# A change to a kernel

A Trainium2 kernel in raw Bass. Each change is traced through the code before it is run; then its result is given, and at the end why.

## The inputs

From the reference program:

~~~python
D_MODEL = 1024
BATCH = 1
SEQ = 512
DEPTH = 1
DEC_BATCH = 8
DEC_SEQ = 8
PAST_LEN = 4096
PAGE_SIZE = 128
CONV_CH = D_MODEL // 2
CONV_WIDTH = 31
N_HEADS = 8
HEAD_DIM = (D_MODEL // 2) // N_HEADS
ATT_W = N_HEADS * HEAD_DIM
N_IDX_HEADS = 8
IDX_DIM = 64
IDX_TOPK_MAX = 256
Q_BLOCK = 128
N_GROUPS = 4
EXPERTS_PER_GROUP = 8
N_EXPERTS = N_GROUPS * EXPERTS_PER_GROUP
TOP_K_IN_GROUP = 2
D_EXPERT = D_MODEL // 4
PLE_DIM = 256
LN_EPS = 1e-5
DEEPNORM_ALPHA = (2.0 * DEPTH) ** 0.25
DEEPNORM_BETA = (8.0 * DEPTH) ** -0.25
IDX_SCALE = (N_IDX_HEADS * IDX_DIM) ** -0.5
IN_SIZES = (CONV_CH, CONV_CH, ATT_W, ATT_W, ATT_W, N_IDX_HEADS * IDX_DIM, IDX_DIM, N_IDX_HEADS, D_MODEL, D_MODEL)
IN_COLS = sum(IN_SIZES)
IN_SPLITS = tuple(int(c) for c in np.cumsum(IN_SIZES)[:-1])
kernel_name = 'hybrid_conv_dsa_hmoe_deepnorm_step'
~~~

The reference program's inputs, by name, type and shape:

~~~text
x_prompt: float32 [1, 512, 1024]
x_sample: float32 [8, 8, 1024]
cache_k: float32 [1, 320, 128, 8, 64]
cache_v: float32 [1, 320, 128, 8, 64]
cache_kidx: float32 [1, 320, 128, 64]
state_conv: float32 [1, 8, 30, 512]
page_table: int32 [8, 32]
p_prompt: float32 [1, 1, 512, 256]
p_sample: float32 [1, 8, 8, 256]
ln0_g: float32 [1024]
ln0_b: float32 [1024]
w_in: float32 [1, 1024, 5192]
b_gate: float32 [1, 2048]
conv_w: float32 [1, 31, 512]
conv_b: float32 [1, 512]
lnc_g: float32 [1, 512]
lnc_b: float32 [1, 512]
w_conv_out: float32 [1, 512, 1024]
w_attn_out: float32 [1, 512, 1024]
w_o: float32 [1, 1024, 1024]
ln1_g: float32 [1, 1024]
ln1_b: float32 [1, 1024]
w_rg: float32 [1, 1024, 4]
b_rg: float32 [1, 4]
w_re: float32 [1, 1024, 32]
b_re: float32 [1, 32]
w_eg: float32 [1, 32, 1024, 256]
w_eu: float32 [1, 32, 1024, 256]
w_ed: float32 [1, 32, 256, 1024]
w_pg: float32 [1, 1024, 1024]
w_pp: float32 [1, 256, 1024]
ln2_g: float32 [1, 1024]
ln2_b: float32 [1, 1024]
~~~

## The kernel

This version passes the check below. Parts that the changes do not touch are left out, as marked.

~~~python
from contextlib import ExitStack
import numpy as np
import concourse.bass as bass
from concourse import mybir
F32 = mybir.dt.float32
I32 = mybir.dt.int32
U32 = mybir.dt.uint32
ALU = mybir.AluOpType
ACT = mybir.ActivationFunctionType
AX = mybir.AxisListType
P = 128
D = 1024
KC = D // P
NP = 512
NB, NQ = 8, 8
NS = NB * NQ
N = NP + NS
HN = N // 2
PT = NP // P
TILES = [(t * P, P) for t in range(PT)] + [(NP, NS)]
NT = len(TILES)
H, HD = 8, 64
CC = H * HD // P
CW = 31
PRE = CW - 1
PAGES, PG, NPOOL = 32, 128, 320
# ... lines 27 to 40 left out
ASC = float(HD ** -0.5)
NEG = -3.0e38
TAKEN = -3.3e38
CUT = -3.2e38
FAR = -1.0e30
C_A, C_B, C_Q, C_K, C_V, C_QI, C_KI, C_GC, C_GA = 0, 512, 1024, 1536, 2048, 2560, 3072, 3144, 4168
GW = 256
# ... lines 48 to 54 stand in the diff
NBLK = NE + NOVER
XR = 6
YR = 4
EARLY = (NOVER + 1) // 2
# ... lines 59 to 73 left out
    kind, n = BLOCKS[p]
# ... lines 75 to 100 left out
    at, col, parts = 0, {}, []
# ... lines 102 to 106 left out
CONST, CCOL = constants()
# ... lines 108 to 113 left out
    kind, a = job[0], job[1:]
# ... lines 115 to 126 left out
    jobs = [("ncS",), ("ncP",)] + [("pi", t, h) for t in range(1, PT) for h in range(H)]
# ... lines 128 to 133 left out
    jobs = [job for gate in GATES[3:] for job in gate] + [("cv", 0), ("croot", 0)]
# ... lines 135 to 139 left out
def sample_jobs():
    def keys(g):
        return [("KQ" if g >= BY_VECTOR else "T", g, j) for j in range(GQ)] if g < NGR else []
    jobs = keys(0)
    for g in range(NGR):
        turned = keys(g + 1)
# ... lines 146 to 157 left out
def merged(lead, rng):
    streams = {"sample": sample_jobs(), "prompt": prompt_jobs(), "branch": branch_jobs()}
    jobs, vector_order, ring, slots = [], [], [], []
# ... lines 161 to 190 left out
        kind, a = job[0], job[1:]
        t = pe
        if kind not in MICRO and len(ring) >= RING:
            t = max(t, act_end[ring[-RING]])
        if kind in ("T", "KQ"):
# ... lines 196 to 242 left out
        kind, a = job[0], job[1:]
# ... lines 244 to 250 left out
        if kind not in MICRO:
            ring.append(job)
        ready = pe
        if kind in ("pi", "qk", "cbP", "cbS", "abP", "abT"):
# ... lines 255 to 258 left out
        if kind in ("pi", "qk", "pt"):
# ... lines 260 to 264 left out
        elif kind in SCALAR:
# ... lines 266 to 277 left out
        elif kind in ("cv", "croot", "cn"):
            settle(lambda j: j[0] == "conv")
            vector(({"cv": "cstat", "croot": "cnorm", "cn": "csilu"}[kind], a[0]), done)
        elif kind in ("cbP", "cbS", "abP", "abT"):
            vector(job, done)
        elif kind in ("QK", "PT", "PV"):
            ready = {"QK": pe, "PT": act_end.get(("EX", a[0])), "PV": pe}[kind]
            vector(({"QK": "max", "PT": "sum", "PV": "om"}[kind], a[0]), ready)
        if kind in ("QK", "PV") and a[0] + 1 < NGR:
# ... lines 287 to 289 left out
    while any(streams.values()):
        half = bool(jobs) and jobs[-1][0] == "qk" and jobs[-1][1] % 2 == 0
# ... lines 292 to 310 left out
        best = plan if best is None or plan[0] < best[0] else best
    return best[1:]
ATTENTION, VJOBS = interleaved()
WO_ORDER = (0, 3, 1, 2)
# ... lines 315 to 332 stand in the diff
            for c in range(2):
                jobs += [(kind + "P", g, c), (kind + "S", g, c)]
    for kind in "kq":
        for g in range(2):
            for c in range(2):
                jobs += [(kind + "P", g, c), (kind + "S", g, c)]
# ... lines 339 to 365 left out
def after(*job):
    return NUM[job] + 1
# ... lines 368 to 373 left out
TJOBS = list(TNUM)
LATE = {j: n for n, j in enumerate(j for j in TJOBS if j[0] in ("wo", "woS", "pg", "pgS", "pp"))}
TAKEN_AT = {}
for _j in TJOBS:
# ... lines 378 to 385 stand in the diff
           + [(g * GW, GW, ("cbP", g, 0), ("cbS", g, 1), "w_conv_out") for g in range(4)]
           + [(g * GW, 2 * GW, ("abP", g, 0), ("abP", g + 1, 1), "w_attn_out") for g in (0, 2)]
           + [(g * GW, GW, ("wo", g, 0), ("woS", WO_ORDER.index(g) // 2), "w_o") for g in range(3)]
           + [(g * GW, GW, ("pg", g, 0), ("pgS", g // 2), "w_pg") for g in range(4)]
           + [(g * GW, GW, ("pp", g, 0), ("pp", g, NT - 1), "w_pp") for g in range(4)])
WGROUPS.sort(key=lambda group: NUM[group[2]])
LAST_USE = [NUM[group[3]] for group in WGROUPS]
assert LAST_USE == sorted(LAST_USE)
# ... lines 394 to 405 stand in the diff
    return GROUP_OF[(kind.rstrip("PS"), job[1])]
CHUNKS = [(0, 80), (80, 160), (160, 224), (224, TOPS)]
MAP_AT = {1: 21, 2: 46}
CLEN = PRE + NP + NB * (PRE + NQ) - PRE
PRODUCTS = {}
_beside = RINGED[NUM[("bP", 1, 0)]:NUM[("offs",)]]
_pace = sum(cost(_j) for _j in _beside) / (PCONV * CW + 0.5)
_n, _due = 0, 0.0
for _j in _beside:
    _due += cost(_j) / _pace
    _take = min(int(_due), PCONV * CW - _n)
    PRODUCTS[_j] = range(_n, _n + _take)
    _n += _take
    _due -= _take
# ... lines 420 to 426 stand in the diff
    n = WSLOTS
    for k in range((NGR - BY_VECTOR) * GQ):
        g, j = divmod(k, GQ)
        at = place[("KQ", BY_VECTOR + g - 1, j)] if g else place[("QK", BY_VECTOR - 1)]
        while place[RINGED[LAST_USE[n - WSLOTS]]] < at:
# ... lines 432 to 438 left out
def program(nc, I, O, S):
    ctx = ExitStack()
    with ctx:
        KB = 256
        arena = ctx.enter_context(nc.sbuf_tensor("arena", [P, 207 * KB + 128], F32))
        top = [0]
        def view(at, shape):
            n = int(np.prod(shape))
            ap = arena[:, at:at + n]
            if len(shape) == 2:
                ap = ap.rearrange("p (a b) -> p a b", b=shape[1])
            elif len(shape) == 3:
                ap = ap.rearrange("p (a b c) -> p a b c", b=shape[1], c=shape[2])
            elif len(shape) == 4:
                ap = ap.rearrange("p (a b c d) -> p a b c d", b=shape[1], c=shape[2], d=shape[3])
            return ap
# ... lines 455 to 459 left out
        def sem(name):
            return ctx.enter_context(nc.semaphore(name))
        cst = take(CONST.shape[1])
        C = {k: cst[:, a:a + n] for k, (a, n) in CCOL.items()}
        ident = C["ident"]
# ... lines 465 to 471 left out
        hT = take(KC, N)
        wring = take(WSLOTS, KC, GW)
        x_at = top[0]
# ... lines 475 to 480 left out
        kiT = [take(4, PAGES, PG // 2), view(ki_at - 4 * PAGES * PG // 2, (4, PAGES, PG // 2))]
        assert ki_at - 4 * PAGES * PG // 2 >= x_at + 2 * P * HD // KXP
        q_at = top[0]
        qT = take(CC, N)
        kT = take(CC, N)
        vtok = take(NT, H * HD)
# ... lines 487 to 495 stand in the diff
        kiS = take(NS)
        kw = take(NT, 72)
        cvec = take(CC, 34)
        bgate = take(16)
        work_at = top[0]
# ... lines 501 to 505 left out
        scn = take(4)
        zsel = take(P)
        wcol = take(NB)
# ... lines 509 to 511 left out
        pti = take(PAGES).bitcast(I32)
        pgi = take(2).bitcast(I32)
        kxi = take(2, KXP).bitcast(I32)
# ... lines 515 to 519 left out
        psm = take(KEYS)
        ptm = take(3, P)
        score = take(NP)
        half_offs = take(2, 2, NS).bitcast(I32)
# ... lines 524 to 530 stand in the diff
        kq = view(work_at + GQ * H * HD + 4 * H * HD, (2, 2, GQ, H))
        knew = view(b_end - CC * NS, (CC, NS))
        om = qiS.rearrange("p b h q -> p (b h q)")
        osum = score
        newsel = view(work_at, (NQ, TOPS))
        pbias = [None] + [view(x_at + KC * N + at, (w,)) for at, w in ((0, 2 * P), (2 * P, 3 * P), (5 * P, 4 * P))]
        lst = view(rel_at, (8, TOPS))
# ... lines 538 to 553 left out
        def region(at, end):
            at = [at]
            def get(*shape):
                a = at[0]
                at[0] += int(np.prod(shape))
                assert at[0] <= end, (shape, at[0], end)
                return view(a, shape)
# ... lines 561 to 617 left out
        ytok = view(x_at, (NT, 2, D))
        assert x_at + NT * 2 * D <= ki_at
        spot = view(tbuf_at, (NT, 2, P))
        assert 6 * D <= 3 * KC * F + 3 * D
        def handed(job, width, rows):
            if job in LATE:
                half = LATE[job] % (2 * TR)
# ... lines 625 to 631 stand in the diff
        h_ready = sem("h_ready")
        var_ready = sem("var_ready")
        root_ready = sem("root_ready")
        h_out = [sem("h_out0"), sem("h_out1")]
        w_in_ = [sem(f"w_in{i}") for i in range(WSLOTS)]
        full = sem("full")
        drained = sem("drained")
        pages_in = sem("pages_in")
        kx_in = [sem(f"kx_in{i}") for i in range(KXS)]
        kxi_ready = sem("kxi_ready")
# ... lines 642 to 721 left out
        spread_ready = sem("spread_ready")
        deviation_ready = sem("deviation_ready")
        out_done = sem("out_done")
        passed = {e: sem(f"{e}_passed") for e in ("pool", "pe", "act", "dve", "sp")}
# ... lines 726 to 736 stand in the diff
                src = I["x_prompt"][at:at + rows, :] if t < PT else I["x_sample"]
                sp.dma_start(xt[0:rows, i % 2, :], src).then_inc(x_in[i % 2], 16)
            def load_w(n):
                if n >= WSLOTS:
                    sp.wait_ge(full, LAST_USE[n - WSLOTS] + 1)
                at, cols = WGROUPS[n][:2]
                if len(WGROUPS[n]) == 4:
                    src = I["w_in"].rearrange("(p k) c -> p k c", k=KC)
                elif WGROUPS[n][4] == "w_pg":
                    src = I["w_pg"].rearrange("(p k) c -> p k c", k=KC)
                else:
                    src = I[WGROUPS[n][4]].rearrange("(k p) c -> p k c", p=P)
                slot = wide_slot(n % WSLOTS) if cols > GW else wring[:, n % WSLOTS, 0:src.shape[1], 0:cols]
                sp.dma_start(slot, src[:, :, at:at + cols]).then_inc(w_in_[n % WSLOTS], 16)
            def load_expert(e):
                s = e % 3
                sp.dma_start(eset[s][:, 0:2 * KC * F], I["w_gu"][e * P:(e + 1) * P, :]).then_inc(up_in[s], 16)
# ... lines 754 to 765 stand in the diff
            def load_queries(k):
                n = BY_VECTOR * GQ + k
                if k == 0:
                    sp.wait_ge(q_out, 16)
# ... lines 770 to 772 left out
                sp.dma_start(qb[:, k % GQ, :], S["q"][n:n + 1, :].to_broadcast([P, H * HD])).then_inc(qb_in[k % GQ], 16)
            for n in range(WSLOTS, len(WGROUPS)):
                for k in QUERIES_BEFORE[n]:
                    load_queries(k)
                if WGROUPS[n][2] == ("wo", 0, 0):
                    sp.wait_ge(full, after("cbS", 3, 1))
                    sp.dma_start(ptok, I["p_prompt"].rearrange("(t p) c -> p t c", p=P)).then_inc(p_in, 16)
                    sp.dma_start(ptoks[0:NS], I["p_sample"]).then_inc(p_in, 16)
                if WGROUPS[n][2] == ("wo", 1, 0):
                    sp.wait_ge(pv_done, NGR)
                    sp.dma_start(wo3, I["w_o"].rearrange("(k p) c -> p k c", p=P)[:, :, 3 * GW:]).then_inc(wo3_in, 16)
                    for i in range(2):
                        sp.wait_ge(h_out[i], 16 * (3 - i))
                    for t, (at, rows) in enumerate(TILES):
                        sp.dma_start(hres[0:rows, t, :], S["h"][at:at + rows, :]).then_inc(hres_in, 16)
                if WGROUPS[n][2] == ("pg", 0, 0):
                    sp.wait_ge(taken, TAKEN_AT[("abP", 3, 1)])
                    sp.wait_ge(st_out, 32 * NT)
                    sp.dma_start(lng1, I["ln1_g"].rearrange("(a d) -> a d", a=1).to_broadcast([P, D])).then_inc(ln_in, 16)
                    sp.dma_start(lnb1, I["ln1_b"].rearrange("(a d) -> a d", a=1).to_broadcast([P, D])).then_inc(ln_in, 16)
                    sp.dma_start(wr, I["w_r"].rearrange("(p k) c -> p k c", k=KC)).then_inc(wr_in, 16)
                    sp.dma_start(br, I["b_r"].rearrange("(a d) -> a d", a=1).to_broadcast([P, NG + NE])).then_inc(wr_in, 16)
                    sp.dma_start(pairid, I["pairid"]).then_inc(wr_in, 16)
                    for t in range(PT - 1):
                        sp.wait_ge(x1_ready, t + 1)
                        sp.dma_start(S["x1"][t * P:t * P + P, :], hres[:, t, :]).then_inc(x1_out, 16)
                    for m in range(n, n + WSLOTS):
                        load_w(m)
                    for t in range(PT - 1, NT):
                        at, rows = TILES[t]
                        sp.wait_ge(x1_ready, t + 1)
                        sp.dma_start(S["x1"][at:at + rows, :], hres[0:rows, t, :]).then_inc(x1_out, 16)
                    sp.wait_ge(full, after("woS", 1))
                    for e in range(3):
                        load_expert(e)
                    sp.dma_start(lng1, I["ln2_g"].rearrange("(a d) -> a d", a=1).to_broadcast([P, D])).then_inc(ln2_in, 16)
                    sp.dma_start(lnb1, I["ln2_b"].rearrange("(a d) -> a d", a=1).to_broadcast([P, D])).then_inc(ln2_in, 16)
# ... lines 810 to 814 left out
            def load_y(t):
                at, rows = TILES[t]
                sp.dma_start(ytok[0:rows, t].rearrange("p j d -> p (j d)"),
                             S["ypair"].rearrange("(n j) d -> n (j d)", j=2)[at:at + rows, :]).then_inc(yt_in[t], 16)
# ... lines 819 to 829 left out
            sp.wait_ge(nc_out, 16 * (NB + 1))
            for t in range(2):
                sp.wait_ge(h_out[t], 16 * (3 - t))
            sp.wait_ge(kt_out[0], 48)
            sp.wait_ge(kt_out[1], 32)
        @block.gpsimd
# ... lines 836 to 850 stand in the diff
                    pl.indirect_dma_start(kx[m % KXS], None, src,
                                          bass.IndirectOffsetOnAxis(ap=kxi[:, i, j:j + 1], axis=0)
                                          ).then_inc(kx_in[m % KXS], 16)
            pl.wait_ge(full, after("sc", 1, 3, 3))
            nc.gpsimd.memset(gluP[:, :, 0:PRE], 0.0).then_inc(glu_ready, 1)
            pl.wait_ge(glu_ready, 1)
            def gated(c):
                pl.wait_ge(drained, after("aS", c // 2, c % 2))
# ... lines 859 to 861 left out
                nc.gpsimd.tensor_tensor(gluP[:, c, PRE:], gluP[:, c, PRE:], convo[:, c, 0:NP], ALU.mult).then_inc(glu_ready, 1)
                pl.wait_ge(glu_ready, 1 + 3 * c + 2)
                nc.gpsimd.tensor_copy(gluS[:, c, :, PRE:], gs[:, c, :].rearrange("p (b q) -> p b q", b=NB)).then_inc(glu_ready, 1)
            def physical_rows(i):
# ... lines 866 to 868 left out
                pl.wait_ge(page_ready, i + 1)
                n = 5 * i
                nc.gpsimd.tensor_tensor(hot, hot, ptf.unsqueeze(2).to_broadcast([P, PAGES, w]), ALU.mult).then_inc(hot_step, 1)
                half = PAGES // 2
                for j in range(4):
                    pl.wait_ge(hot_step, n + 1 + j)
                    nc.gpsimd.tensor_tensor(hot[:, 0:half], hot[:, 0:half], hot[:, half:2 * half], ALU.add).then_inc(hot_step, 1)
                    half //= 2
                pl.wait_ge(hot_step, n + 5)
                nc.gpsimd.tensor_tensor(lst[:, 2, c0:c1], hot[:, 0], hot[:, 1], ALU.add).then_inc(row_ready, 1)
            def conv(c):
                a = acc[:, c % 2]
                for w in range(1, CW):
# ... lines 882 to 886 left out
                    pl.wait_ge(prod_ready, c * CW + w + 1)
                    if w > 1:
                        pl.wait_ge(conv_add, k)
                    if w < CW - 1:
                        nc.gpsimd.tensor_tensor(a[:, 0:CLEN], a[:, 0:CLEN], p[:, 0:CLEN], ALU.add).then_inc(conv_add, 1)
                    else:
# ... lines 893 to 895 left out
                        nc.gpsimd.tensor_tensor(convo[:, c, 0:NP], a[:, 0:NP], p[:, 0:NP], ALU.add).then_inc(conv_add, 1)
# ... lines 897 to 904 left out
            pl.wait_ge(conv_ready, PCONV)
            pl.wait_ge(conv_add, PCONV * (CW - 1))
            pl.wait_ge(drained, after("offs"))
# ... lines 908 to 914 left out
            for g in range(NGR):
                if 0 < g <= BY_VECTOR:
                    pl.wait_ge(lg_full, g)
                for j in range(GQ):
                    if g > BY_VECTOR:
                        pl.wait_ge(kq_mul, (g - 1 - BY_VECTOR) * GQ + j + 1)
                    gather_half(g, j, 0, k_in)
                if g:
                    pl.wait_ge(pv_done, g)
                for j in range(GQ):
                    gather_half(g, j, 1, v_in)
            pl.wait_ge(wr_in, 48)
            pl.wait_ge(full, after("pT", NT - 1))
            nc.gpsimd.memset(xg, 0.0).then_inc(xg_clear, 1)
            pl.wait_ge(xg_clear, 1)
            pl.wait_ge(table_ready, 1)
            def load_over_up(k):
                if k >= 2:
                    pl.wait_ge(u_full, POS[("over", OVERS[k - 2])] + 1)
                elif k == 0:
                    pl.wait_ge(full, after("pp", 3, NT - 1))
# ... lines 936 to 938 left out
            def load_over_down(k):
                if k:
                    pl.wait_ge(y_full, POS[("over", OVERS[k - 1])] + 1)
# ... lines 942 to 944 left out
            def gather(p):
                if p >= XR:
                    pl.wait_ge(xt_full, p - XR + 1)
# ... lines 948 to 951 left out
            def scatter(p):
                i = block_id(p)
                pl.wait_ge(y_act, p + 1)
# ... lines 955 to 976 left out
        def _(pe):
# ... lines 978 to 988 left out
            def weights(c0, c1):
                return wring[:, group.slot, :, c0:c1]
            def feature_rows(out, w, a, b):
                for k in range(KC):
                    mm = nc.tensor.matmul(out, w[:, k], hT[:, k, a:b], start=(k == 0), stop=(k == KC - 1))
                return mm
# ... lines 995 to 999 left out
            def paired_rows(out, src, pair):
                for k in range(KC):
                    for half in range(2):
                        mm = nc.tensor.matmul(out[NS * half:NS * half + NS, 0:GW], src[:, k, NP:N], pair[half][:, k],
                                              start=(k == 0), stop=(k == KC - 1))
                return mm
            def slot_of(kind, g):
                return wring[:, GROUP_OF[(kind, g)] % WSLOTS, :, 0:GW]
            pairs = []
            def head_sums(c, b):
                pe.wait_ge(drained, after("sc", 1, c, b))
# ... lines 1011 to 1056 left out
            def turn_weights(g):
# ... lines 1058 to 1062 left out
                nc.tensor.transpose(PS[4 + m % 2][0:NS, 2 * P:3 * P], psm[:, 2 * P:KEYS], ident).then_inc(k_turned, 1)
# ... lines 1064 to 1080 left out
            for job in JOBS:
# ... lines 1082 to 1090 left out
                        values(*a)
                    elif kind == "OS":
                        own_rows(*a)
                    continue
# ... lines 1095 to 1101 stand in the diff
                    mm = nc.tensor.transpose(ps[:, 136:152], vec_rows[0:16, 1, 0:P], ident[0:16, 0:16])
                elif kind == "hT":
                    t, s = a
# ... lines 1105 to 1111 stand in the diff
                    mm = feature_rows(ps[:, 0:HN], weights(a[1] * P, a[1] * P + P), 0, HN)
                elif kind in ("gcS", "gaS"):
                    mm = feature_rows(ps[:, 0:HN], weights(a[1] * P, a[1] * P + P), HN, N)
                elif kind == "ncS":
                    pe.wait_ge(glu_ready, 1 + 3 * CC)
                    for c in range(CC):
                        mm = nc.tensor.transpose(ps[0:NS, c * P:(c + 1) * P], gs[:, c, :], ident)
# ... lines 1119 to 1145 left out
                elif kind == "pv":
                    t, h = divmod(a[0], H)
                    pe.wait_ge(drained, after("pt", a[0] + 1))
# ... lines 1149 to 1165 left out
                elif kind == "abS":
                    if a[0] == 0:
                        pe.wait_ge(drained, after("oT"))
# ... lines 1169 to 1173 left out
                elif kind == "abT":
                    pe.wait_ge(drained, after("abS", a[0]))
                    for j in range(2):
                        mm = nc.tensor.transpose(ps[:, j * P:(j + 1) * P], brow[:, a[0], j * P:(j + 1) * P], ident)
                elif kind in ("cbP", "cbS", "abP"):
                    src = convo if kind[0] == "c" else oT
                    if job == ("cbP", 0, 0):
                        pe.wait_ge(csilu_ready, NT)
                    if job == ("abP", 0, 0):
                        pe.wait_ge(drained, after("pv", UNITS - 2))
# ... lines 1184 to 1206 left out
                elif kind == "pT":
                    rows = TILES[a[0]][1]
                    pe.wait_ge(p_in, 32)
                    src = ptok[:, a[0]] if a[0] < PT else ptoks[0:NS]
                    for j in range(PLE // P):
                        mm = nc.tensor.transpose(ps[:, j * P:j * P + rows], src[0:rows, j * P:(j + 1) * P], ident[0:rows, 0:rows])
                elif kind == "rt":
                    pe.wait_ge(wr_in, 48)
                    pe.wait_ge(drained, after("x1T", a[0], 1))
# ... lines 1216 to 1231 left out
                elif kind == "x1T":
# ... lines 1233 to 1235 left out
                    src = hres[0:rows, t, :].rearrange("r (p k) -> r k p", k=KC)
                    for j in range(4):
                        mm = nc.tensor.transpose(ps[:, j * P:j * P + rows], src[:, 4 * s + j, :], ident[0:rows, 0:rows])
                elif kind == "qiP":
                    mm = feature_rows(ps[:, :], weights(a[1] * P, a[1] * P + P), 0, NP)
                elif kind in ("kP", "qP", "bP", "aP"):
                    mm = feature_rows(ps[:, 0:HN], weights(a[1] * P, a[1] * P + P), 0, HN)
                elif kind in ("kS", "qS", "bS", "aS"):
# ... lines 1244 to 1258 stand in the diff
                    mm = nc.tensor.matmul(ps[:, 0:NB], zsel[0:NS, :], C["bsel"][0:NS, :], start=True, stop=True)
                elif kind == "kxT":
                    i, p, s = a
                    m = i * KXP + p
                    if s == 0:
                        pe.wait_ge(kx_in[m % KXS], 16 * (m // KXS + 1))
# ... lines 1265 to 1267 left out
                elif kind == "sc":
                    i, c, b = a
                    if job == ("sc", 0, 0, 0):
                        pe.wait_ge(drained, after("kxT", 1, KXP - 1, 1))
                        pe.wait_ge(w2_ready, NB)
# ... lines 1273 to 1275 left out
                    for i in range(2):
# ... lines 1277 to 1281 left out
                        mm.then_inc(full, 1)
                    n = 4 * c + b
                    if n:
                        head_sums((n - 1) // 4, (n - 1) % 4)
                    if n == 15:
# ... lines 1287 to 1292 stand in the diff
                                                  kiS[64 * d:64 * d + 64, nb * NQ + d:nb * NQ + NQ:2], start=True, stop=True)
                elif kind == "scnew":
                    pe.wait_ge(drained, after("scn"))
                    pe.wait_ge(w2_ready, NB)
                    for nb in range(NB):
# ... lines 1298 to 1301 left out
                elif kind == "ktok":
                    at, rows = TILES[a[0]]
                    if a[0] == 0:
                        pe.wait_ge(drained, after("kS", 1, 1))
                    for c in range(CC):
                        mm = nc.tensor.transpose(ps[0:rows, c * P:(c + 1) * P], kT[:, c, at:at + rows], ident)
                elif kind == "qtok":
                    pe.wait_ge(drained, after("qS", 1, 1))
# ... lines 1310 to 1319 left out
                mm.then_inc(full, 1)
# ... lines 1321 to 1347 left out
            def hid_turn(p):
# ... lines 1349 to 1351 left out
                nc.tensor.transpose(PS[4][:, 0:P], hid[:, p % 2, :], ident).then_inc(ht_full, 1)
# ... lines 1353 to 1374 left out
            pe.wait_ge(drained, len(RINGED))
# ... lines 1376 to 1414 left out
        def _(act):
            act.dma_start(vec_rows[0:34, 0, :], I["cvec"]).then_inc(vec_in, 16)
            act.dma_start(vec_rows[0:16, 1, 0:P], I["b_gate"].rearrange("(r c) -> r c", c=P)).then_inc(vec_in, 16)
            cp = ACT.Copy
# ... lines 1419 to 1421 left out
            def hand_over(job, width, rows=P, func=cp, scale=1.0):
                i = TNUM[job] - (2 * TR if job in LATE else TR)
                if i >= 0:
                    old = TJOBS[i]
                    if old[0] == "qk":
                        act.wait_ge(full, after("pt", old[1]))
# ... lines 1428 to 1430 left out
            def conv_product(m):
# ... lines 1432 to 1440 left out
                else:
# ... lines 1442 to 1446 left out
                    nc.scalar.activation(prod[:, k % 3, 0:CLEN], glu[:, c, w:w + CLEN], cp, scale=tap).then_inc(prod_ready, 1)
# ... lines 1448 to 1452 left out
            def keys_act(g, j):
# ... lines 1454 to 1457 left out
                for t in range(2):
                    m = TURN[("T", g, j, t)]
                    act.wait_ge(k_turned, m + 1)
                    nc.scalar.activation(kts[:, j, :, t * P:(t + 1) * P], PS[4 + m % 2].rearrange("p (c k) -> p c k", c=CC), cp).then_inc(k_act, 1)
# ... lines 1462 to 1467 left out
            def weights_act(g):
# ... lines 1469 to 1472 left out
                nc.scalar.activation(ptm.rearrange("p t r -> p (t r)"), PS[4 + m % 2][:, 0:3 * P], cp).then_inc(k_act, 1)
            roots = NT
            for job in JOBS:
# ... lines 1476 to 1493 left out
                act.wait_ge(full, n + 1)
                if kind == "vec":
                    nc.scalar.activation(bgate, ps[:, 136:152], cp)
                    ins = nc.scalar.activation(cvec, ps[:, 0:136].rearrange("p (c r) -> p c r", c=CC), cp)
                elif kind == "hT":
                    t, s = a
                    at, rows = TILES[t]
# ... lines 1501 to 1516 stand in the diff
                elif kind == "kw":
                    at, rows = TILES[a[0]]
                    ins = nc.scalar.activation(kw[0:rows, a[0], :], ps[0:rows, 0:72], cp)
                elif kind == "wcol":
                    ins = nc.scalar.activation(wcol, ps[:, 0:NB], cp)
                elif kind == "kxT":
# ... lines 1523 to 1589 left out
                elif kind == "pt":
                    w = a[0] // H + 1
                    if a[0] == 0:
                        act.wait_ge(nc_out, 16 * (NB + 1))
# ... lines 1594 to 1597 left out
                elif kind == "cv":
                    rows = TILES[a[0]][1]
                    if a[0] >= 2:
                        act.wait_ge(full, after("cn", a[0] - 2))
# ... lines 1602 to 1648 left out
                ins.then_inc(drained, 1)
# ... lines 1650 to 1658 left out
                if kind == "ncP":
                    act.wait_ge(drained, n + 1)
# ... lines 1661 to 1663 left out
                if kind == "vec":
                    for s in range(2):
                        act.dma_start(ktok[0:120, s, :], I["state"][120 * s:120 * s + 120, :]).then_inc(vec_in, 16)
                for m in PRODUCTS.get(job, ()):
                    conv_product(m)
                if kind == "kw":
                    act.wait_ge(drained, n + 1)
                    dst = O["kidx_p"][at:at + rows, :] if a[0] < PT else O["kidx_s"]
                    act.dma_start(dst, kw[0:rows, a[0], 0:64]).then_inc(st_out, 16)
                if kind == "ktok":
                    at = TILES[t][0]
                    act.wait_ge(drained, n + 1)
                    dst = O["k_p"][at:at + rows, :] if t < PT else O["k_s"]
                    act.dma_start(dst, ktok[0:rows, t % 2, :]).then_inc(kt_out[t % 2], 16)
                if kind == "qtok":
                    act.wait_ge(drained, n + 1)
                    act.dma_start(S["q"], score[0:NS, :]).then_inc(q_out, 16)
                if kind == "v" and a[0] == 1:
                    at, rows = TILES[a[1]]
                    act.wait_ge(drained, n + 1)
                    act.dma_start(O["v_p"][at:at + rows, :], vtok[0:rows, a[1], :]).then_inc(st_out, 16)
                if kind == "vS":
                    act.wait_ge(drained, n + 1)
# ... lines 1687 to 1692 left out
            def rows_act(p):
# ... lines 1694 to 1696 left out
                nc.scalar.activation(ys[:, p % YR, :], PS[5 + p % 2][:, :], cp).then_inc(y_act, 1)
# ... lines 1698 to 1707 left out
        @block.vector
        def _(dve):
            steps = [0]
            def step(ins):
# ... lines 1712 to 1725 stand in the diff
                nc.vector.tensor_scalar(mv[0:rows, 2:3], mv[0:rows, 1:2], EPS, None, ALU.add).then_inc(var_ready, 1)
# ... lines 1727 to 1746 stand in the diff
            step(nc.vector.tensor_tensor(work[:, HALF:], scn, C["newmask"], ALU.add))
            for c in range(4):
                dve.wait_ge(summed, 4 * c + 4)
                step(nc.vector.tensor_scalar(work[:, c * 512:(c + 1) * 512], PS[4 + c][:, :], ISC, None, ALU.mult))
# ... lines 1751 to 1754 left out
            for r in range(TOPS // 8):
# ... lines 1756 to 1759 left out
                for c0, c1 in CHUNKS:
                    if c1 == r * 8 + 8:
# ... lines 1762 to 1768 left out
                        V.tensor_tensor(view(hot_at, (PAGES, c1 - c0)), page[:, c0:c1].unsqueeze(1).to_broadcast([P, PAGES, c1 - c0]),
                                        C["pagecol"].unsqueeze(2).to_broadcast([P, PAGES, c1 - c0]), ALU.is_equal).then_inc(page_ready, 1)
# ... lines 1771 to 1800 left out
            def slot(job, width, rows=P):
                dve.wait_ge(drained, NUM[job] + 1)
                return handed(job, width, rows)
            dve.wait_ge(drained, after("offs"))
            V.tensor_copy(qs, qT[:, :, NP:N]).then_inc(qs_ready, 1)
# ... lines 1806 to 1815 left out
            V.tensor_copy(kts[:, :, :, TOPS:], kT[:, :, NP:N].unsqueeze(1).to_broadcast([P, GQ, CC, NS])).then_inc(ps_clear, 1)
            V.tensor_copy(knew, kT[:, :, NP:N]).then_inc(ps_clear, 1)
# ... lines 1818 to 1832 left out
            def conv_tap(c, w):
# ... lines 1834 to 1836 left out
                src = (gluP[:, c, w:w + NP], gluS[:, c, :, w:w + NQ])
# ... lines 1838 to 1845 left out
            def head_score(t, h):
# ... lines 1847 to 1851 left out
                sc = pbias[t]
# ... lines 1853 to 1858 left out
            def select_round(t, r):
                w = (t + 1) * P
                sc = pbias[t]
# ... lines 1862 to 1897 left out
            for job in VJOBS:
# ... lines 1899 to 1905 left out
                elif kind == "bias":
                    sc = pbias[a[0]]
# ... lines 1908 to 2171 left out
def kernel(**inputs):
# ... lines 2173 to 2177 left out
    arrays = {
# ... lines 2179 to 2182 left out
        "pt_rows": np.tile(np.repeat(pt, NQ, 0), (2, 1)), "pt_cols": pt.reshape(2, P).T,
# ... lines 2184 to 2198 left out
    I = {k: nc.dram_tensor("in_" + k, v.shape, mybir.dt.from_np(v.dtype), kind="ExternalInput").ap() for k, v in arrays.items()}
# ... lines 2200 to 2203 left out
    S = {"x1": nc.dram_tensor("scr_x1", [N, D], F32, kind="Internal").ap(),
         "ypair": nc.dram_tensor("scr_ypair", [2 * N, D], F32, kind="Internal").ap(),
         "h": nc.dram_tensor("scr_h", [N, D], F32, kind="Internal").ap(),
         "q": nc.dram_tensor("scr_q", [NS, H * HD], F32, kind="Internal").ap()}
# ... lines 2208 to 2215 left out
~~~

## The check

Each version is built for the chip and then run in the instruction-level simulator with its race detector on. The run must end, and the outputs must be finite and agree with the reference within bounds. A version can fail by a data race, a semaphore race, a deadlock, NaN or inf, wrong values, a read of memory that it has not written, or a refusal by the build. The simulator fills memory that was never written with NaN and refuses most reads of bytes that still belong to an earlier tile.

## Change 1, to the kernel above

~~~diff
--- before.py
+++ after.py
@@ -48,7 +48,7 @@
 WSLOTS = 3
 RING = 4
 TR = 4
-KXS = 4
+KXS = 6
 KXP = 8
 BLK = 64
 NOVER = (2 * N - NE) // (BLK + 1)
@@ -315,18 +315,16 @@
 def schedule():
     jobs = []
     jobs += [("vec",)]
-    jobs += [("hT", PT, s) for s in range(2)]
-    jobs += [("qiS", 0), ("qiS", 1), ("kiS",), ("kw", PT), ("wcol",)]
-    for p in range(KXP):
-        jobs += [("kxT", 0, p, s) for s in range(2)]
-        if p % 2:
-            jobs += [("hT", p // 2, s) for s in range(2)]
-    jobs += [("scn",), ("scnew",)]
-    jobs += [("kxT", 1, p, s) for p in range(KXP) for s in range(2)]
+    def turned(i, *pages):
+        return [("kxT", i, p, s) for p in pages for s in range(2)]
+    jobs += turned(0, 0, 1) + [("hT", PT, 0), ("hT", PT, 1)] + turned(0, 2) + [("kw", PT), ("qiS", 0)]
+    jobs += turned(0, 3) + [("kiS",), ("qiT", 0)] + turned(0, 4) + [("wcol",)] + turned(0, 5, 6, 7)
+    jobs += [("scn",)] + turned(1, 0) + [("scnew",)] + turned(1, *range(1, KXP))
     jobs += [("sc", i, c, b) for c in range(4) for b in range(4) for i in range(2)]
+    jobs += [("hT", t, s) for t in range(PT) for s in range(2)]
+    jobs += [("kiP",)] + [("kw", t) for t in range(PT)]
     for g in range(2):
         jobs += [("qiP", g, c) for c in range(2)]
-    jobs += [("kiP",)] + [("kw", t) for t in range(PT)]
     jobs += [("state", s) for s in range(2)]
     for g in range(2):
         for kind in "ba":
@@ -378,8 +376,7 @@
     if _j[0] != "qk":
         TAKEN_AT[_j] = len(TAKEN_AT) + 1
 LN_ORDER = [PT] + list(range(PT))
-WGROUPS = ([(C_QI + g * GW, GW, ("qiS", g), ("qiP", g, 1)) for g in range(2)]
-           + [(C_KI, 72, ("kiS",), ("kw", PT - 1))]
+WGROUPS = ([(C_KI, 72, ("kw", PT), ("kw", PT - 1)), (C_QI, GW, ("qiS", 0), ("qiP", 0, 1)), (C_QI + GW, GW, ("qiT", 0), ("qiP", 1, 1))]
            + [(at + g * GW, GW, (kind + "P", g, 0), (kind + "S", g, 1))
               for kind, at, n in (("b", C_B, 2), ("a", C_A, 2), ("k", C_K, 2), ("q", C_Q, 2), ("gc", C_GC, 4), ("ga", C_GA, 4)) for g in range(n)]
            + [(C_V + g * GW, GW, ("v", g, 0), ("vS", 0)) for g in range(2)]
@@ -394,12 +391,12 @@
 GROUP_OF = {}
 for _n, _g in enumerate(WGROUPS):
     _kind = _g[2][0]
-    GROUP_OF[(_kind.rstrip("PS"),) + _g[2][1:2]] = _n
-WKINDS = ("qiS", "qiP", "kiS", "kiP", "kw", "bP", "bS", "aP", "aS", "kP", "kS", "qP", "qS", "v", "gcP", "gcS", "gaP", "gaS",
+    GROUP_OF[{"kw": ("ki",), "qiT": ("qi", 1)}.get(_kind, (_kind.rstrip("PS"),) + _g[2][1:2])] = _n
+WKINDS = ("qiP", "kiP", "kw", "bP", "bS", "aP", "aS", "kP", "kS", "qP", "qS", "v", "gcP", "gcS", "gaP", "gaS",
           "cbP", "cbS", "abP", "abS", "wo", "pg", "pp")
 def group_of(job):
     kind = job[0]
-    if kind in ("kiS", "kiP", "kw"):
+    if kind in ("kiP", "kw"):
         return GROUP_OF[("ki",)]
     if kind in ("abP", "abS"):
         return GROUP_OF[("ab", job[1] // 2 * 2 if kind == "abP" else 2 * job[1])]
@@ -420,7 +417,7 @@
 assert _n == PCONV * CW
 GROUP_AT = {g[2]: n for n, g in enumerate(WGROUPS)}
 PG0 = GROUP_AT[("pg", 0, 0)]
-ROOT_BEFORE = {("hT", PT, 0): 0, ("qiS", 0): 1, ("kxT", 0, 0, 0): 2, ("kxT", 0, 2, 0): 3, ("kxT", 0, 4, 0): 4}
+ROOT_BEFORE = {("kxT", 0, 0, 0): 0, ("kxT", 0, 7, 0): 1, ("kxT", 1, 2, 0): 2, ("kxT", 1, 5, 0): 3, ("sc", 0, 0, 0): 4}
 def query_loads():
     before = {n: [] for n in range(len(WGROUPS))}
     place = {j: i for i, j in enumerate(JOBS)}
@@ -487,9 +484,11 @@
         qiT = take(CC, NP)
         kiP = take(NP)
         xt = view(q_at, (2, D))
-        ht = view(q_at + 2 * D, (2, D))
-        lng = view(q_at + 4 * D, (D,))
-        lnb = view(q_at + 5 * D, (D,))
+        ht = view(q_at + 2 * D, (NT, D))
+        lng = view(q_at + 7 * D, (D,))
+        lnb = view(q_at + 8 * D, (D,))
+        qi_rows = view(q_at + 9 * D, (GW,))
+        assert 9 * D + GW <= 2 * CC * N + NT * H * HD + CC * NP + NP
         kt_at = top[0]
         ktok = take(2, H * HD)
         qiS = take(NB, H, NQ)
@@ -524,7 +523,7 @@
         b_end = top[0] = top[0] + 448
         tbuf_at = top[0]
         tbuf = take(TR, 512)
-        kx = [view(at + i * P * HD // KXP, (P * HD // KXP,)) for at in (x_at, tbuf_at) for i in range(2)]
+        kx = [view(at + i * P * HD // KXP, (P * HD // KXP,)) for at in (x_at, tbuf_at, work_at) for i in range(2)]
         kts = view(work_at, (GQ, CC, KEYS))
         qb = view(work_at, (GQ, H * HD))
         prods = view(work_at + GQ * H * HD, (2, 2, H * HD))
@@ -625,7 +624,9 @@
                 return tbuf[0:rows, half // 2, half % 2 * GW:half % 2 * GW + width]
             return tbuf[0:rows, TNUM[job] % TR, 0:width]
         PS = [ctx.enter_context(nc.psum_tensor(f"ps{i}", [P, 512], F32)) for i in range(8)]
+        ident_in = sem("ident_in")
         const_in = sem("const_in")
+        norm_in = sem("norm_in")
         vec_in = sem("vec_in")
         x_in = [sem("x_in0"), sem("x_in1")]
         norm_step = sem("norm_step")
@@ -726,11 +727,11 @@
         block = ctx.enter_context(nc.Block())
         @block.sync
         def _(sp):
+            sp.dma_start(pgi, I["pt_cols"]).then_inc(pages_in, 16)
             sp.dma_start(xt[0:NS, 0, :], I["x_sample"]).then_inc(x_in[0], 16)
-            sp.dma_start(cst, I["const"]).then_inc(const_in, 16)
-            sp.dma_start(lng, I["ln0_g"].rearrange("(a d) -> a d", a=1).to_broadcast([P, D])).then_inc(const_in, 16)
-            sp.dma_start(lnb, I["ln0_b"].rearrange("(a d) -> a d", a=1).to_broadcast([P, D])).then_inc(const_in, 16)
-            sp.dma_start(pti, I["pt_rows"]).then_inc(const_in, 16)
+            sp.dma_start(cst[:, 0:P], I["const"][:, 0:P]).then_inc(ident_in, 16)
+            sp.dma_start(lng, I["ln0_g"].rearrange("(a d) -> a d", a=1).to_broadcast([P, D])).then_inc(norm_in, 16)
+            sp.dma_start(lnb, I["ln0_b"].rearrange("(a d) -> a d", a=1).to_broadcast([P, D])).then_inc(norm_in, 16)
             def load_x(i):
                 t = LN_ORDER[i]
                 at, rows = TILES[t]
@@ -754,12 +755,14 @@
                 sp.dma_start(eset[s][:, 2 * KC * F:], I["w_dn"][e * P:(e + 1) * P, :]).then_inc(down_in[s], 16)
             load_w(0)
             load_w(1)
+            sp.dma_start(cst[:, P:], I["const"][:, P:]).then_inc(const_in, 16)
+            load_w(2)
             load_x(1)
-            load_w(2)
+            sp.dma_start(pti, I["pt_rows"]).then_inc(const_in, 16)
             for i, t in enumerate(LN_ORDER):
                 at, rows = TILES[t]
                 sp.wait_ge(h_ready, i + 1)
-                sp.dma_start(S["h"][at:at + rows, :], ht[0:rows, i % 2, :]).then_inc(h_out[i % 2], 16)
+                sp.dma_start(S["h"][at:at + rows, :], ht[0:rows, i, :]).then_inc(h_out[i % 2], 16)
                 if i + 2 < NT:
                     load_x(i + 2)
             sp.dma_start(O["conv_s"][:, 0:PRE - NQ, :], I["state"].rearrange("(b r) c -> b r c", b=NB)[:, NQ:, :]).then_inc(stdone, 16)
@@ -836,15 +839,14 @@
         def _(pl):
             nc.gpsimd.memset(bias, 0.0).then_inc(vpad_ready, 1)
             nc.gpsimd.memset(qz, 0.0).then_inc(qz_clear, 1)
-            pl.dma_start(pgi, I["pt_cols"]).then_inc(pages_in, 16)
             pl.wait_ge(pages_in, 16)
-            for j in range(KXP):
-                nc.gpsimd.tensor_scalar(kxi[:, :, j], pgi, KXP, j, ALU.mult, ALU.add).then_inc(kxi_ready, 1)
-            pl.wait_ge(kxi_ready, KXP)
             src = I["cache_kidx"].rearrange("a (j r) d -> (a j) (r d)", j=KXP)
             for i in range(2):
                 for j in range(KXP):
                     m = i * KXP + j
+                    if i == 0:
+                        nc.gpsimd.tensor_scalar(kxi[:, :, j], pgi, KXP, j, ALU.mult, ALU.add).then_inc(kxi_ready, 1)
+                        pl.wait_ge(kxi_ready, j + 1)
                     if m >= KXS:
                         o = m - KXS
                         pl.wait_ge(full, after("kxT", o // KXP, o % KXP, 1))
@@ -1095,7 +1097,7 @@
                 group(job)
                 ps = bank(job)
                 if kind == "vec":
-                    pe.wait_ge(const_in, 64)
+                    pe.wait_ge(ident_in, 16)
                     pe.wait_ge(vec_in, 32)
                     for c in range(CC):
                         mm = nc.tensor.transpose(ps[:, c * 34:c * 34 + 34], vec_rows[0:34, 0, c * P:(c + 1) * P], ident[0:34, 0:34])
@@ -1105,7 +1107,7 @@
                     rows = TILES[t][1]
                     i = LN_ORDER.index(t)
                     pe.wait_ge(h_ready, i + 1)
-                    src = ht[0:rows, i % 2, :].rearrange("r (p k) -> r k p", k=KC)
+                    src = ht[0:rows, i, :].rearrange("r (p k) -> r k p", k=KC)
                     for j in range(4):
                         mm = nc.tensor.transpose(ps[:, j * P:j * P + rows], src[:, 4 * s + j, :], ident[0:rows, 0:rows])
                 elif kind in ("gcP", "gaP"):
@@ -1244,15 +1246,22 @@
                     mm = feature_rows(ps[:, 0:HN], weights(a[1] * P, a[1] * P + P), HN, N)
                 elif kind == "qiS":
                     pe.wait_ge(drained, after("hT", PT, 1))
+                    pe.wait_ge(w_in_[GROUP_OF[("qi", 1)] % WSLOTS], 16)
+                    mm = paired_rows(ps, hT, [slot_of("qi", i) for i in range(2)])
+                elif kind == "qiT":
+                    pe.wait_ge(drained, after("qiS", 0))
                     for j in range(2):
-                        mm = feature_rows(ps[:, j * NS:(j + 1) * NS], weights(j * P, j * P + P), NP, N)
+                        mm = nc.tensor.transpose(ps[:, j * P:(j + 1) * P], qi_rows[:, j * P:(j + 1) * P], ident)
                 elif kind == "kiP":
                     for d in range(2):
                         mm = feature_rows(ps[64 * d:64 * d + 64, :], weights(0, 64), 0, NP)
                 elif kind == "kiS":
+                    pe.wait_ge(drained, after("kw", PT))
                     for d in range(2):
-                        mm = feature_rows(ps[64 * d:64 * d + 64, 0:NS], weights(0, 64), NP, N)
+                        mm = nc.tensor.matmul(ps[64 * d:64 * d + 64, 0:NS], kw[0:NS, PT, 0:64], ident[0:NS, 0:NS], start=True, stop=True)
                 elif kind == "kw":
+                    if a[0] == PT:
+                        pe.wait_ge(drained, after("hT", PT, 1))
                     mm = token_rows(ps[0:TILES[a[0]][1], 0:72], weights(0, 72), a[0])
                 elif kind == "wcol":
                     pe.wait_ge(z_ready, 1)
@@ -1287,6 +1296,7 @@
                         head_sums(c, b)
                     continue
                 elif kind == "scn":
+                    pe.wait_ge(drained, after("qiT", 0))
                     for nb in range(NB):
                         for d in range(2):
                             mm = nc.tensor.matmul(ps[64 * d:64 * d + 64, nb * 4:nb * 4 + 4], qiS[64 * d:64 * d + 64, nb].rearrange("p h q -> p (h q)"),
@@ -1501,16 +1511,18 @@
                     ins = nc.scalar.activation(hT[:, 4 * s:4 * s + 4, at:at + rows],
                                                ps.rearrange("p (j r) -> p j r", j=4)[:, :, 0:rows], cp)
                 elif kind == "qiP":
-                    if a == (0, 0):
-                        act.wait_ge(h_out[0], 48)
-                        act.wait_ge(h_out[1], 32)
                     ins = nc.scalar.activation(qiT[:, 2 * a[0] + a[1], :], ps[:, :], cp)
                 elif kind == "qiS":
-                    for d in range(2):
-                        for e in range(2):
-                            ins = nc.scalar.activation(qiS[64 * d:64 * d + 64, :, 4 * a[0] + e:4 * a[0] + 4:2, :],
-                                                       ps[64 * e:64 * e + 64, 0:2 * NS].rearrange("p (j b q) -> p b j q", j=2, b=NB), cp)
+                    ins = nc.scalar.activation(qi_rows, ps[:, 0:GW], cp)
+                elif kind == "qiT":
+                    for half in range(2):
+                        for d in range(2):
+                            for e in range(2):
+                                src = ps[64 * e:64 * e + 64, 0:2 * P].rearrange("p (j h b q) -> p h b j q", j=2, h=2, b=NB)
+                                ins = nc.scalar.activation(qiS[64 * d:64 * d + 64, :, 4 * half + e:4 * half + 4:2, :], src[:, half], cp)
                 elif kind == "kiP":
+                    act.wait_ge(h_out[0], 48)
+                    act.wait_ge(h_out[1], 32)
                     ins = nc.scalar.activation(kiP, ps[:, :], cp)
                 elif kind == "kiS":
                     ins = nc.scalar.activation(kiS, ps[:, 0:NS], cp)
@@ -1712,14 +1724,10 @@
                 steps[0] += 1
                 ins.then_inc(norm_step, 1)
                 dve.wait_ge(norm_step, steps[0])
-            dve.wait_ge(const_in, 64)
             def entry_norm(t):
                 rows = TILES[LN_ORDER[t]][1]
-                x, h = xt[0:rows, t % 2, :], ht[0:rows, t % 2, :]
+                x, h = xt[0:rows, t % 2, :], ht[0:rows, t, :]
                 dve.wait_ge(x_in[t % 2], 16 * (t // 2 + 1))
-                if t >= 2:
-                    dve.wait_ge(h_out[t % 2], 16 * (t // 2))
-                    dve.wait_ge(full, after("hT", LN_ORDER[t - 2], 1))
                 nc.vector.bn_stats(st[0:rows, 0, :], x[:, 0:512])
                 step(nc.vector.bn_stats(st[0:rows, 1, :], x[:, 512:1024]))
                 step(nc.vector.bn_aggr(mv[0:rows, 0:2], st[0:rows]))
@@ -1727,20 +1735,24 @@
                 dve.wait_ge(root_ready, t + 1)
                 step(nc.vector.reciprocal(mv[0:rows, 2:3], mv[0:rows, 3:4]))
                 step(nc.vector.tensor_scalar(h, x, mv[0:rows, 0:1], mv[0:rows, 2:3], ALU.subtract, ALU.mult))
+                if t == 0:
+                    dve.wait_ge(norm_in, 32)
                 step(nc.vector.tensor_tensor(h, h, lng[0:rows], ALU.mult))
                 nc.vector.tensor_tensor(h, h, lnb[0:rows], ALU.add).then_inc(h_ready, 1)
             entry_norm(0)
-            entry_norm(1)
+            dve.wait_ge(ident_in, 16)
+            dve.wait_ge(const_in, 32)
             dve.wait_ge(drained, after("kw", PT))
             nc.vector.tensor_tensor(zsel[0:NS, :].rearrange("p (a h q) -> p a h q", a=2, h=H),
                                     C["qsel"][0:NS, :].rearrange("p (a h q) -> p a h q", a=2, h=H),
                                     kw[0:NS, NT - 1, 64:72].unsqueeze(1).unsqueeze(3).to_broadcast([NS, 2, H, NQ]),
                                     ALU.mult).then_inc(z_ready, 1)
-            entry_norm(2)
+            entry_norm(1)
             dve.wait_ge(drained, after("wcol"))
             for b in range(NB):
                 nc.vector.tensor_scalar(w2[:, b, :], C["w2mask"][:, b * 32:(b + 1) * 32], wcol[:, b:b + 1], None,
                                         ALU.mult).then_inc(w2_ready, 1)
+            entry_norm(2)
             entry_norm(3)
             entry_norm(4)
             dve.wait_ge(drained, after("scnew"))
~~~

### Trace

1. The hunks in order.
- KXS goes from 4 to 6.
- `schedule()` is reordered: keys are turned first, a `qiT` job appears, and prompt `hT`, `kiP` and `kw` move behind `sc`, ahead of `qiP`.
- WGROUPS becomes ki, qi0, qi1 in slots 0, 1, 2.
- GROUP_OF keys are remapped, and `qiS` and `kiS` leave WKINDS.
- ROOT_BEFORE is moved.
- `ht` gets NT slots, `lng` and `lnb` move, and `qi_rows` is new.
- `kx` gains two slots at `work_at`.
- `const_in` is split into `ident_in`, `const_in` and `norm_in`.
- SP loads are reordered and `pgi` moves to SP. Pool builds `kxi` per page.
- PE gets new `qiS`, `qiT` and `kiS`, plus an `scn` wait.
- ACT gets new evacuations, and the `h_out` waits move to `kiP`.
- DVE loses the reuse waits and its norms are reordered.

2. Space at `q_at`, in floats. qT is 0..2304, kT 2304..4608, vtok 4608..7168, qiT 7168..9216, kiP 9216..9728. The new views are xt 0..2048, ht 2048..7168, lng 7168..8192, lnb 8192..9216, qi_rows 9216..9472. The assert compares 9472 with 9728 and holds. No two new views overlap.

3. Is anything overwritten too early there? The first target written is kiP, over `qi_rows`. Its reader is the PE job `qiT`, drained long before. ACT waits `h_out[0]` 48 (i = 0, 2, 4) and `h_out[1]` 32 (i = 1, 3) at `kiP`, so every store of `ht` has landed. `qiP` follows on ACT and writes over lng and lnb. `hT` of the last tile waited `h_ready` 5, so DVE has finished reading them. This closes. With five `ht` slots, each written once, the removed `h_out` and `full` waits in `entry_norm` guard nothing any more.

4. x slots. `load_x(2)` follows `h_ready` 1, and `load_x(3)` follows `h_ready` 2. `x_in[0]` is waited at 16, 32, 48, and each increment is issued after the previous wait was met. No shared count is ambiguous.

5. kx slots. For m=6, o=0 waits `full` of `kxT(0,0,1)`. For m=15, o=9 waits `kxT(1,1,1)`. PE waits `kx_in[m % 6]` at 16*(m//6+1): m=0 gives 16, m=8 gives 32 on slot 2, m=15 gives 48 on slot 3. PE visits pages in order 0..7 for both i, so the order matches. Slots 4 and 5 cover `work_at` 0..2048. DVE writes `work[:, c*512...]` only after `summed` 4, which follows `sc`, and `sc` waits `drained` of `kxT(1,7,1)`. The earlier write is `work[:, HALF:]`; the value of HALF and the take of `work` are left out, but four 512-column blocks precede it. `vec_rows` is placed in left-out lines. The ACT load of `ktok` held until after `vec` fits an alias there rather than in `work`.

6. Constants. `ident_in` 16 gates PE at `vec`. DVE waits `ident_in` 16 and `const_in` 32 (rest of cst, pti) before using C. PE reads `C["bsel"]` in `wcol` only after `z_ready`, which DVE raises after those waits. That ident fills the first P columns rests on the left-out `constants()`. `norm_in` 32 comes before lng is read.

7. Deadlock over roots? Root 0 comes before `kxT(0,0,0)` and needs only x_sample. `hT(PT)` then gets `h_ready` 1. `kw(PT)` drains, DVE raises `z_ready`, and then norm 1 runs. `wcol` comes before `kxT(0,7,0)`, so ACT reaches root 1. DVE then sees `wcol` drained and writes w2, so `scnew` can run before root 2 at `kxT(1,2,0)`. Root 3 is at `kxT(1,5,0)` and root 4 at `sc(0,0,0)`. `load_x(4)` needs only `h_ready` 3. There is no cycle. SP reaches load 3 after `h_ready` 5, and the `kP`-like jobs come later.

8. Index query values. `paired_rows` puts group 0 in partitions 0..63 and group 1 in 64..127 of one bank, interleaved with `start` at k=0 for each. By the Trainium skill's PSUM page, `first_mm` clears bits only in the quadrants written, so the two groups are independent. Output is 64 x 256 per half. `qiT` transposes two 128-column blocks; partition is 64e+dim, column is j*128+64*half+8b+q. The view `(j h b q)` and the destination heads 4*half+e step 2 give head 4*half+2j+e. That is right.

9. `kiS`: lhsT `kw[0:64, PT, 0:64]` times ident 64 x 64 gives the transpose, dims by tokens, after `drained` of `kw(PT)`. `scn` waits `qiT` drained, and `kiS` drained earlier on ACT. This closes.

10. Weight arrival for `qiS`. It reads slots 1 and 2. The explicit wait is `w_in_[GROUP_OF[("qi", 1)] % WSLOTS]` at 16, slot 2 only. Slot 1 is filled by `load_w(1)`, which has its own semaphore. Does `group(job)` wait for slot 1? `qiS` left WKINDS, so a gate by WKINDS would leave out the wait on slot 1's own semaphore. A gate by first job (`GROUP_AT`, built from `g[2]`) would wait slot 1 at `("qiS", 0)` and slot 2 only at `("qiT", 0)`, which is exactly what the lone explicit wait would complement. The body of `group` is left out. Naming a transposing job as the first job of group 2 fits the second form.

11. Group order. First uses are `kw(PT)` < `qiS` < `qiT`; last uses are `kw(3)` < `qiP(0,1)` < `qiP(1,1)`. The assert holds. `GROUP_OF` gives ("ki",), ("qi",0), ("qi",1), which match `group_of` for kiP, kw and qiP.

12. Pool. `kxi[:, :, j]` is waited at j+1 before its gather, and the i=1 pass reuses finished columns. `pages_in` is now fed from SP with no wait ahead of it.

13. Weighing. Memory reuse, counts, roots and layouts close on printed lines. The riskiest access is the read of slot 1 by `qiS`, whose own wait depends on the unseen `group`. The first-job reading explains the printed lines better, so the forecast is a pass, with that access as the main risk.

Verdict before the run: it passes the check (chance of passing: 66 in 100).

### Result

The version failed with a data race.

~~~text
RaceCondition: Single-core race (core 0)
READ(arena) without proper synchronization with prior op WRITE(arena) which is Activation instruction #98, but this READ is only synchronized with Activation instructions through #97.
Prior Instruction I-7711 : ACT Activation wait:S[full]>=80 out=[dt.float32@arena_set+4368:[[53120, 128], [576, 4], [1, 128]]] in=[dt.float32@ps3_set:[[512, 128], [1, 512]], 0, 1, 0] func=ActivationFunctionType.Copy  update:S[drained]++1
Current Instruction I-2545 :  PE Matmult out=[dt.float32@ps2_set:[[512, 64], [1, 512]]] in=[dt.float32@arena_set+4112:[[53120, 128], [1, 512]], dt.float32@arena_set+7440:[[53120, 128], [1, 64]]] start_tensor_calc=False stop_tensor_calc=False tile_size=(128, 64) tile_position=(0, 0) 
~~~

## Trying a fix

The PE matmul I-2545 reads `arena` from 4112, 512 columns, with 64 columns of weights from 7440, into 64 partitions of `ps2`: this is `kiP`. With rows of 576 and `wring` behind `hT`, the offsets give k = 4 and an `hT` base of 1808. The ACT write at 4368 is then `hT(2,1)`, and its `full` >= 80 agrees with the job count. The change puts `kiP` (job 82) right behind `hT(3,1)` (job 81). With `RING = 4`, the bank wait likely proves only job 78, `hT(2,0)`, drained, which fits "through #97". Jobs 79 to 81 remain open, so `hT(3,0)` and `hT(3,1)` are exposed too. PE has to wait for `hT(PT - 1, 1)` before `kiP`. ACT drains in order, so one wait covers all tiles and also the `kw(t)` and `qiP` jobs behind it.

~~~diff
--- before.py
+++ after.py
@@ -1254,4 +1254,5 @@
                         mm = nc.tensor.transpose(ps[:, j * P:(j + 1) * P], qi_rows[:, j * P:(j + 1) * P], ident)
                 elif kind == "kiP":
+                    pe.wait_ge(drained, after("hT", PT - 1, 1))
                     for d in range(2):
                         mm = feature_rows(ps[64 * d:64 * d + 64, :], weights(0, 64), 0, NP)
~~~

`kiP` is the first reader of the prompt columns of `hT`, and the wait covers every evacuation of them. ACT needs only `full` of `hT(3,1)`, which PE raises before this wait, so no cycle arises, and no count or space changes. `qiS` stands earlier on PE and drew no message, which speaks for its weights. The remaining risk is a later fault hidden by this one, in the overlays or in left-out readers of the moved buffers. Chance of passing: 84 in 100.

The patched version passed the check.

The run confirms that the added wait closes the reported race and that no second fault shows in the simulator (the patched version was not run on a chip). It cures the fault and keeps the change. It gives up one overlap: the products with k = 0 to 3 need only `after("hT", PT - 1, 0)`, so the wait could be split in `feature_rows`. The order from bank reuse is a guess at left-out lines, marked as likely.

## Why change 1 failed

The rule that decides the case is in the message and in the Trainium skill's overview: engines are ordered only through semaphores. In the passing kernel the first reader of the prompt columns was `qiP`, behind the `sc` jobs. `("sc", 0, 0, 0)` waits `drained` for the last `kxT`, which ACT drains after every prompt `hT`, so PE had that order already. The change moved the prompt `hT` jobs behind that wait. A chip could read stale or unwritten `hT` (not run).

The trace in hindsight. No step visited the prompt read. Step 1 noted that "prompt `hT`, `kiP` and `kw` move behind `sc`", and steps 3 and 11 took `kiP` only for what is overwritten and for group order. That its input had been drained was assumed.

The printed code showed the gap: `kw(PT)` and `qiS` have explicit waits on `after("hT", PT, 1)`, while the `kiP` branch has none.

Step 13, "Memory reuse, counts, roots and layouts close", left out the order from producer to reader. Its forecast was false, and so was its choice of the slot 1 read as the riskiest access: the patched version keeps those lines unchanged and passes.

To carry over. When a job list is reordered, take each read whose reader, producer or covering wait has moved against the others, and find a wait that the reading engine passes before the read and that proves the last producer on another engine finished. That wait may stand in another job, as the one at `("sc", 0, 0, 0)` did. Where the only cover is the distance in a ring of four banks, it is lost once the distance falls below four, and the read then needs another wait.
